# A change to a kernel

A Trainium2 kernel in raw Bass. Each change is traced through the code before it is run; then its result is given, and at the end why.

## The inputs

From the reference program:

~~~python
D_MODEL = 1024
BATCH = 1
SEQ = 256
DEPTH = 2
GRID_W = 64
CTX_LEN = 256
N_MIXERS = 3
N_MOD = 9
FFN_HIDDEN = 256 * ((8 * D_MODEL + 767) // 768)
FFN_RESIDUAL = 0.5
DN_HEAD_DIM = 128
DN_HEADS = D_MODEL // DN_HEAD_DIM
DN_CONV = 5
DN_CHUNK = 64
SWA_HEAD_DIM = 64
SWA_HEADS = D_MODEL // SWA_HEAD_DIM
SWA_KV_HEADS = SWA_HEADS // 4
WINDOW = 128
ATTN_BLOCK = 128
RET_HEADS = 4
RET_QK_DIM = D_MODEL // RET_HEADS
RET_V_DIM = 2 * RET_QK_DIM
RET_CHUNK = 128
ROPE_BASE = 10000.0
EPS = 1e-6
DEPTH_2 = 1
MEM_LEN = 256
NEG_INF = -1e30
CONV_DIM = D_MODEL
CONV_KERNEL = 31
SSD_INNER = 2 * D_MODEL
SSD_HEAD_DIM = 64
SSD_HEADS = SSD_INNER // SSD_HEAD_DIM
SSD_GROUPS = 4
SSD_STATE = 128
SSD_CONV = 4
SSD_CHUNK = 128
SSD_XBC = SSD_INNER + 2 * SSD_GROUPS * SSD_STATE
ATTN_HEADS = 16
ATTN_KV_HEADS = 4
ATTN_HEAD_DIM = 64
ATTN_DIM = ATTN_HEADS * ATTN_HEAD_DIM
ATTN_KV_DIM = ATTN_KV_HEADS * ATTN_HEAD_DIM
ATTN_WINDOW = 128
REL_BUCKETS = 32
REL_MAX_DIST = 128
XATTN_HEADS = 4
def setup_inputs(seed=0):
    out = dict(first_inputs(seed))
    for name, value in second_inputs(seed + 1).items():
        if name != "x":
            out[name + "_2"] = value
    return out
def setup_inputs(seed=0):
    import zlib
    import numpy as np
    out = dict(_drawn_inputs(seed))
    spreads = {}
    factors = {'norm_g': 5.744,
     'dn_o_gain': 8.0,
     'swa_q_gain': 8.0,
     'swa_k_gain': 8.0,
     'swa_sink': 8.0,
     'rel_table_2': 28.777,
     'norm_mix_2': 4.604,
     'gate_bias_2': 31.88,
     'conv_dw_b_2': 31.827,
     'conv_ln_g_2': 39.525,
     'conv_ln_b_2': 184.73,
     'ssd_conv_b_2': 32.759,
     'ssd_D_2': 200.0,
     'ssd_norm_g_2': 30.564,
     'attn_q_norm_2': 8.0,
     'attn_k_norm_2': 8.0,
     'attn_sinks_2': 200.0,
     'norm_xattn_2': 8.0,
     'norm_mem_2': 8.0,
     'xattn_q_norm_2': 8.0,
     'xattn_k_norm_2': 8.0,
     'norm_mlp_2': 14.176}
    for name, (base, spread) in spreads.items():
        noise = np.random.default_rng([zlib.crc32(name.encode()), seed]).standard_normal(out[name].shape)
        drawn = base * np.exp(spread * noise) if base else spread * noise
        out[name] = __import__('jax').numpy.asarray(drawn.astype(out[name].dtype))
    for name, factor in factors.items():
        out[name] = (out[name] * factor).astype(out[name].dtype)
    return out
~~~

## The kernel

This version passes the check below. Parts that the changes do not touch are left out, as marked.

~~~python
from contextlib import ExitStack
import concourse.bass as bass
from concourse import mybir
F32 = mybir.dt.float32
F32R = mybir.dt.float32r
ACT = mybir.ActivationFunctionType
ALU = mybir.AluOpType
AX_X = mybir.AxisListType.X
P = 128
D = 1024
KT = D // P
CTX, LAT = 256, 256
TOK = CTX + LAT
FFN = 2816
FT = FFN // P
# ... lines 16 to 18 left out
LANDS, SLOTS = 3, 4
# ... lines 20 to 27 left out
class Progress:
    def __init__(self, sem, steps, counted):
        self.sem, self.steps, self.counted, self.count = sem, steps, counted, 0
    def mark(self, *names):
        self.count += 1
        for name in names:
            assert self.steps.setdefault(name, self.count) == self.count, f"two steps are called {name}"
        return self.sem, 1
    def after(self, *name):
        if name not in self.steps:
            assert not self.counted, f"nothing makes {name}"
            return self.sem, 1
        return self.sem, self.steps[name]
class Feed:
    def __init__(self, plan):
# ... lines 43 to 49 stand in the diff
    def ahead(self, stream, tiles):
        return min(self.base[stream] + tiles // UNIT + SLOTS, len(self.source))
PACKS = {
    "cond_pack": [("cond", (8, 2)), ("ada_b", (288,)), ("norm_g", (96,)), ("ident", (128,)), ("sel", (8,)), ("eps", (1,)),
                  ("ones", (128,)), ("norm_mem", (8,))],
    "pack": [("until", (2, 128)), ("behind", (2, 128)), ("sel64", (2,)), ("rot", (128,)),
             ("dn_conv", (24, 5)), ("dn_dt_bias", (64,)), ("dn_a_log", (64,)), ("dn_o_gain", (1,)),
             ("swa_gains", (2,)), ("swa_sink", (16,)), ("eps_width", (1,)), ("eps_xattn", (1,)),
             ("norm_mix", (8,)), ("gate_bias", (24,)), ("conv_dw_w", (8, 31)), ("conv_dw_b", (8,)), ("conv_ln_g", (8,)),
             ("conv_ln_b", (8,)), ("ssd_conv_w", (24, 4)), ("ssd_conv_b", (24,)), ("ssd_dt_bias", (64,)),
# ... lines 60 to 69 stand in the diff
        n *= s
    return n
class Kit:
    def __init__(self, nc, ctx, dram, steps, counted):
        self.nc, self.dram, self.counted = nc, dram, counted
        sem = lambda name: ctx.enter_context(nc.semaphore(name))
        self.PE, self.AC, self.DV, self.PO = (
            Progress(sem(name), steps.setdefault(name, {}), counted)
            for name in ("pe_done", "act_done", "dve_done", "pool_done"))
        self.landed = [sem(f"weights_landed_{n}") for n in range(LANDS)]
        self.ada_landed = [sem(f"ada_landed_{n}") for n in range(ADA_FIRST)]
        self.row_landed = [sem(f"ada_rows_landed_{n}") for n in range(ROW_LANDS)]
# ... lines 82 to 88 stand in the diff
        self.WH, self.WL = (f(n, SLOTS, 1024, dtype=F32R) for n in ("weights_hi", "weights_lo"))
        self.B = [ctx.enter_context(nc.psum_tensor(f"bank{b}", [P, BANK], F32)) for b in range(4)]
        self.upper = ctx.enter_context(nc.psum_tensor("upper_banks", [P, 4 * BANK], F32))
# ... lines 92 to 100 left out
            self.C[name] = t
        self.cond32 = f("cond32", KT, 32)
        self.mod, self.scale, self.gate = f("mod", 288), f("scale", 2, 3, 16), f("gate", 2, 3, 16)
# ... lines 104 to 110 stand in the diff
        assert end <= self.region_end, f"{name} ends {end - self.region_end} bytes past the region"
        return self.nc.alloc_sbuf_tensor_at(name, [P, *shape], dtype, offset=self.region + offset)
    def places(self):
        at = self.at
        r = lambda name, kb, *shape: at(name, int(kb * KB), *shape, dtype=F32R)
        f = lambda name, kb, *shape: at(name, int(kb * KB), *shape)
        self.n_hi, self.n_lo = r("normed_hi", 0, KT, TOK), r("normed_lo", 16, KT, TOK)
# ... lines 118 to 120 left out
        self.sil, self.sq = f("silus", 120, 2, TOK), f("squares", 120, 2, TOK)
        self.ada = [f(f"ada_first{u}", 32 + 8 * u, 2048) for u in range(ADA_FIRST)]
        self.row = [f(f"ada_rows{n}", at, D) for n, at in enumerate((128, 135.5, 139.5, 143.5))]
        self.row_out = f("ada_products", 124, D)
# ... lines 125 to 130 stand in the diff
        self.dg = {n: f("dn_" + n, 133 + .25 * m, 64) for m, n in enumerate(("g", "beta", "gc", "eg_neg", "ekd", "ea"))}
        self.o_hi, self.o_lo = r("dn_o_hi", 32, KT, TOK), r("dn_o_lo", 48, KT, TOK)
        self.level = f("dn_level", 126, 2 * SMALL + 1, BLK)
# ... lines 134 to 136 left out
        self.qkt, self.qg, self.Y = [one("qkt2", 136)] + two("qkt", 0), [one("qg2", 140)] + two("qg", 8), one("y", 24)
# ... lines 138 to 140 left out
        self.p6 = f("dn_p6", 129.5, CHUNKS, 64)
        self.vtok = [f(f"dn_vtok{p}", 96 + 2 * p, CHUNKS, P) for p in range(2)]
        self.at_, self.ps, self.wt = two("at", 104), one("ps", 112), one("wt", 116)
        self.vnew, self.vnd, self.S = ([f(f"dn_{n}{d}", 120 + m + .5 * d, P) for d in range(2)] for m, n in enumerate(("vnew", "vnd", "state")))
# ... lines 145 to 166 left out
        self.cme, self.st = f("ssd_cme", 10, 3, 2, P), f("ssd_st", 15, 2, P)
# ... lines 168 to 177 left out
def feed_act(k, act, limit):
    F = k.F
    while F.hi_made < limit:
        u = F.hi_made
        act.wait_ge(k.landed[u % LANDS], 16 * (u // LANDS + 1))
        if u >= SLOTS:
            act.wait_ge(*k.PE.after("unit used", u - SLOTS))
        k.nc.scalar.activation(k.WH[:, u % SLOTS, :], k.W[:, u % LANDS, :], ACT.Copy).then_inc(*k.AC.mark(("unit hi", u)))
        F.hi_made += 1
def feed_pool(k, pool, limit):
    F = k.F
    while F.lo_made < limit:
        u = F.lo_made
        pool.wait_ge(*k.AC.after("unit hi", u))
        k.nc.gpsimd.tensor_tensor(k.WL[:, u % SLOTS, :], k.W[:, u % LANDS, :], k.WH[:, u % SLOTS, :].bitcast(F32),
                                  ALU.subtract).then_inc(*k.PO.mark(("unit lo", u)))
        F.lo_made += 1
def three(nc, out, lhs, rhs, start, stop):
    (lh, ll), (rh, rl) = lhs, rhs
    nc.tensor.matmul(out, ll, rh, start=start, stop=False, skip_group_check=True)
    nc.tensor.matmul(out, lh, rl, start=False, stop=False, skip_group_check=True)
    return nc.tensor.matmul(out, lh, rh, start=False, stop=stop, skip_group_check=True)
def tile_parts(k, pe, stream, tile, width=P):
    per = 1024 // width
    u, at = k.F.base[stream] + tile // per, tile % per * width
# ... lines 203 to 205 left out
def linear(k, pe, st, stream, n_tiles, depth, x, tokens, freed, ready=None, first=1, beside=None, banks=4):
# ... lines 207 to 210 left out
        mm = three(nc, k.B[n % banks][:, 0:tokens], w, x(d), d == 0, d == depth - 1)
# ... lines 212 to 218 left out
    def begin(n):
# ... lines 220 to 237 left out
def half_tokens(c):
    return slice(c * CTX, (c + 1) * CTX)
def linear_halves(k, pe, st, stream, n_tiles, depth, x, freed, norm, beside=None):
# ... lines 241 to 244 left out
        mm = three(nc, k.B[n][:, half_tokens(c)], w, [a[:, half_tokens(c)] for a in x(d)], d == 0 and c == 0, d == depth - 1)
# ... lines 246 to 252 left out
    def begin(n):
# ... lines 254 to 293 left out
LATE = {"norm01": (KT - 1,), "norm02": (KT - 2, KT - 1), "norm10": (KT - 1,), "norm11": (KT - 1,)}
# ... lines 295 to 301 left out
        for at in (2 * c, 2 * c + 1):
# ... lines 303 to 309 left out
    for at in (2 * c, 2 * c + 1):
        mm = k.nc.tensor.transpose(ck(k.B[5], at), k.rr[:, at:at + 1].to_broadcast([P, P]), k.C["ident"])
    mm.then_inc(*k.PE.mark((norm, "spread", c)))
def out_halves_pe(k, pe, st, stream, depth, x, freed, ready, norm, first=1):
    late = LATE[norm]
    linear(k, pe, st, stream, late[0], depth, x, TOK, freed, ready, first=first)
# ... lines 316 to 325 left out
    for at, (n, c, d) in enumerate(back):
# ... lines 327 to 336 left out
    mm = three(k.nc, late_bank(k, norm, n, c), w, [a[:, half_tokens(c)] for a in x(d)], d == 0 and n == LATE[norm][0], d == depth - 1)
# ... lines 338 to 344 left out
def late_act(k, act, norm, stream, parts):
    late, base = LATE[norm], k.F.base[stream]
    rms = lambda c: slice(2 * c, 2 * c + 2)
    def square(n, c):
# ... lines 349 to 351 left out
        k.nc.scalar.activation(k.sq[:, n % 2, half_tokens(c)], k.X[:, n, half_tokens(c)], ACT.Square).then_inc(*k.AC.mark((norm, "sq", n, c)))
    def root(c):
        act.wait_ge(*k.PE.after(norm, "stat", c))
        sums = k.B[4][:].rearrange("p (c t) -> p c t", t=P)[:, rms(c), 0]
# ... lines 356 to 361 stand in the diff
    k.nc.scalar.activation(k.rms[:, 95:96], k.C["eps"], ACT.Sqrt)
    for n in late:
# ... lines 364 to 376 left out
def scaled_at(k, d):
    return k.B[6 + d % 2][:, 0:CTX]
# ... lines 379 to 383 left out
def late_dve(k, dve, st, norm, gate, parts):
# ... lines 385 to 401 left out
    def low(d, c):
        dve.wait_ge(*k.AC.after(norm, "hi", d, c))
        nc.vector.scalar_tensor_tensor(k.n_lo[:, d, half_tokens(c)], scaled_at(k, d), parts[c][3](d),
                                       k.n_hi[:, d, half_tokens(c)].bitcast(F32), ALU.add, ALU.subtract).then_inc(*k.DV.mark((norm, "lo", d, c)))
# ... lines 406 to 440 left out
        mm = nc.tensor.matmul(k.B[7][:, 8 * m:8 * m + 8], k.pieces[:, m * P:(m + 1) * P], k.C["sel"], start=True, stop=True)
# ... lines 442 to 449 left out
def ada_dve(k, dve, u):
# ... lines 451 to 454 left out
    dve.wait_ge(*k.PE.after("ada turned", u))
    at = slice(16 * v, 16 * v + 16)
    by_tile = lambda t: t.rearrange("p (j m c) -> p m j c", j=4, m=2)
    nc.vector.tensor_tensor(by_tile(k.mod[:, at]), k.B[7][:, 0:16].rearrange("p (m j c) -> p m j c", m=2, j=4),
                            by_tile(k.C["ada_b"][:, at]), ALU.add).then_inc(*k.DV.mark(("ada mod", v)))
# ... lines 460 to 462 left out
def ada_whole_dve(k, dve, v):
    nc = k.nc
    l, n, j = v // 9, v % 9 // 3, v % 3
    if j:
        dve.wait_ge(*k.DV.after("ada mod", v))
        m = k.mod[:, 16 * v:16 * v + 16]
        if j == 1:
            g = k.C["norm_g"][:, (l * 3 + n) * 16:(l * 3 + n + 1) * 16]
            nc.vector.scalar_tensor_tensor(k.scale[:, l, n, :], m, 1.0, g, ALU.add, ALU.mult).then_inc(*k.DV.mark(("ada scale", l, n)))
# ... lines 472 to 478 stand in the diff
def rows_pe(k, pe, st):
    for c in range(2):
# ... lines 481 to 484 left out
def rows_dma(k, act, st, p):
    a, b = ROWS[st]
    first = a if p == 0 else min(rows_until(st, p - 2) + ROW_LANDS - 1 if p >= 2 else a + ROW_LANDS - 1, b)
    if st == "mlp00" and p == 0:
        act.wait_ge(k.v_stored, 16)
    for r in range(first, min(rows_until(st, p - 1) + ROW_LANDS - 1 if p else a + ROW_LANDS - 1, b)):
        if r - ROWS_FIRST >= ROW_LANDS:
            act.wait_ge(*k.DV.after("ada row", r - ROW_LANDS))
        act.dma_start(k.row[r % ROW_LANDS][:], k.dram["w_ada_rows"][r - ROWS_FIRST]).then_inc(k.row_landed[r % ROW_LANDS], 16)
# ... lines 494 to 509 left out
def busy_pe(k, n, bank=6):
# ... lines 511 to 518 left out
        if not last and st not in QUIET:
# ... lines 520 to 533 left out
    s, bank = k.sqs[:, 0:tokens], k.B[SUM_BANK.get(st, 7)][:, 0:tokens]
# ... lines 535 to 537 left out
def rms_act(k, act, st, tokens, bank=4):
    act.wait_ge(*k.PE.after(st, "stat", KT - 1))
    n = tokens // P
    sums = k.B[bank][:].rearrange("p (c t) -> p c t", t=P)[:, 0:n, 0]
    k.nc.scalar.activation(k.rms[:, 0:n], sums, ACT.Sqrt, scale=1.0 / D, bias=k.C["eps"]).then_inc(*k.AC.mark((st, "rms")))
QUIET = ("norm00", "norm xattn")
def spread_pe(k, pe, st, tokens, bank=5):
    if st not in QUIET:
# ... lines 546 to 548 left out
        mm = k.nc.tensor.transpose(k.B[bank][:, c * P:(c + 1) * P], k.rr[:, c:c + 1].to_broadcast([P, P]), k.C["ident"])
    mm.then_inc(*k.PE.mark((st, "spread")))
    if st not in QUIET:
        busy_pe(k, BUSY[tokens])
BUSY = {TOK: 7, LAT: 4}
def norm_act(k, act, st, work, hi, parts, beside=lambda d: None):
    for d in range(KT):
        beside(d)
        for n, (a, b, scale, shift) in enumerate(parts):
            act.wait_ge(*k.DV.after(st, "scaled", d, n))
            k.nc.scalar.activation(hi(d)[:, a:b], work(d)[:, a:b], ACT.Identity,
                                   bias=shift(d) if shift else 0.0).then_inc(*k.AC.mark((st, "hi", d, n)))
# ... lines 561 to 564 left out
def norm_scaled_dve(k, dve, st, d, src, work, parts, bank=5):
# ... lines 566 to 570 left out
def norm_low_dve(k, dve, st, d, work, hi, lo, parts):
    for n, (a, b, scale, shift) in enumerate(parts):
        dve.wait_ge(*k.AC.after(st, "hi", d, n))
        k.nc.vector.scalar_tensor_tensor(lo(d)[:, a:b], work(d)[:, a:b], shift(d), hi(d)[:, a:b].bitcast(F32), ALU.add,
                                         ALU.subtract).then_inc(*k.DV.mark(*([(st, "lo", d)] if n == len(parts) - 1 else [])))
# ... lines 576 to 580 left out
        if d and st in MODULATED:
# ... lines 582 to 585 left out
def norm_pool(k, pool, st, work, hi, lo):
    if st in MODULATED:
        pool.wait_ge(*k.DV.after(st, "lo", KT - 1))
        return
    for d in range(KT):
        pool.wait_ge(*k.AC.after(st, "hi", d, 0))
        k.nc.gpsimd.tensor_tensor(lo(d), work(d), hi(d).bitcast(F32), ALU.subtract).then_inc(*k.PO.mark((st, "lo", d)))
def modulated(k, l, n, first=0):
    col = lambda c: lambda d: k.scale[:, l, n, 2 * d + c:2 * d + c + 1]
    shift = lambda c: lambda d: k.mod[:, ((l * 9 + n * 3) * KT + d) * 2 + c:((l * 9 + n * 3) * KT + d) * 2 + c + 1]
# ... lines 596 to 601 stand in the diff
    def beside(n):
# ... lines 603 to 614 stand in the diff
            act.wait_ge(*k.PE.after(st, "acc", n))
            if p >= 2:
                act.wait_ge(*k.DV.after(st, "lo", p - 2))
            nc.scalar.activation(k.sil[:, p % 2, 0:tokens], k.B[n % 4][:, 0:tokens], ACT.Silu).then_inc(*k.AC.mark((st, "silu", p)))
        else:
            act.wait_ge(*k.DV.after(st, "raw", p))
# ... lines 621 to 629 stand in the diff
        nc.vector.tensor_tensor(s, s, k.B[(2 * p + 1) % 4][:, 0:tokens], ALU.mult).then_inc(*k.DV.mark((st, "raw", p)))
        dve.wait_ge(*k.AC.after(st, "hi", p))
# ... lines 632 to 643 stand in the diff
    return lambda d: k.DV.after(up, "lo", max(d, FT - 3)) if d in (0, FT - 2, FT - 1) else None
def out_pe(k, pe, st, stream, depth, x, tokens, freed, ready, stat=None, first=1, beside=None, late=False):
    def after(n):
        if beside is not None:
            beside(n)
    linear(k, pe, st, stream, KT, depth, x, tokens, freed, ready, first=first, beside=after)
    if stat and not late:
        sums_pe(k, pe, stat, tokens)
def out_act(k, act, st, stream, depth, tokens, stat=None, first=1):
# ... lines 653 to 656 left out
def out_dve(k, dve, st, tokens, gate=None, stat=None):
    nc = k.nc
    first = TOK - tokens
    tiles = LATE[stat][0] if stat in LATE else KT
# ... lines 661 to 684 left out
def delta_pe(k, pe):
    nc, st = k.nc, "dn"
# ... lines 687 to 691 left out
    def beside(n):
# ... lines 693 to 730 left out
    nc, st = k.nc, "dn"
    B, dg, tmp = k.B, k.dg, k.ab_tmp
# ... lines 733 to 794 left out
    nc, st = k.nc, "dn"
    B, dg, tmp, C = k.B, k.dg, k.ab_tmp, k.C
# ... lines 797 to 843 left out
        mm = k.nc.tensor.matmul(ck(bank, c), lhs[:, c, :], rhs[:, c, :], start=True, stop=True)
# ... lines 845 to 860 left out
        mm = k.nc.tensor.matmul(bank[to, c * 64:c * 64 + 64], lhs(c), rhs(c), start=True, stop=True)
# ... lines 862 to 864 left out
        mm = k.nc.tensor.transpose(ck(bank, c), src(c), k.C["ident"])
# ... lines 866 to 882 left out
    for bank, rhs, name, d in ((k.B[6], kh, "kk", 0), (k.B[7], qh, "kq", 1)):
# ... lines 884 to 928 left out
        mm = nc.tensor.matmul(ck(k.B[2 + d], c), k.Y[d][:, c, :], k.vtok[i % 2][:, c, :], start=c == 0, stop=True,
                              skip_group_check=True)
# ... lines 931 to 961 left out
        mm = k.nc.tensor.matmul(k.B[5][:, 256 + 64 * c:320 + 64 * c], ck(k.osq, c), k.C["ones"][:, 0:64], start=True, stop=True)
# ... lines 963 to 969 left out
        levels, after = i < DN_HEADS, i + 1 < DN_HEADS
# ... lines 971 to 1055 left out
    nc, B, dg = k.nc, k.B, k.dg
# ... lines 1057 to 1084 left out
        at = slice(4 * (i + 1 - n), 4 * (i + 1))
# ... lines 1086 to 1088 left out
        levels, after = i < DN_HEADS, i + 1 < DN_HEADS
# ... lines 1090 to 1168 left out
def heads_dve(k, dve):
    nc, B, dg, C = k.nc, k.B, k.dg, k.C
    w4 = lambda t: flat(t[:])
    per_chunk = lambda t, c, d, i: column(t, (c * 2 + d) * 8 + i)
    def sums(i, s, d):
# ... lines 1174 to 1200 left out
        levels, after = i < DN_HEADS, i + 1 < DN_HEADS
# ... lines 1202 to 1249 left out
    for half in range(2):
# ... lines 1251 to 1257 left out
    for half in range(2):
        at = slice(16 * half, 16 * half + 16)
# ... lines 1260 to 1274 left out
        self.st, self.q, self.keys, self.v, (self.o_hi, self.o_lo) = st, q, keys, v, o
        self.sc, self.pt, self.cols = sc, pt, cols
        self.n_tokens, self.first, self.blocks = n_tokens, first, blocks
# ... lines 1278 to 1285 left out
        mm = k.nc.tensor.matmul(k.B[bank][:, at + 2 * c:at + 2 * c + 2], k.sq[:, n % 2, c * P:(c + 1) * P], sel,
                                start=True, stop=True)
# ... lines 1288 to 1295 left out
def window_project_pe(k, pe, w, norm, before):
    nc, st, x = k.nc, w.st, w.x
# ... lines 1298 to 1346 left out
    def beside(n):
# ... lines 1348 to 1377 left out
    st = w.st
# ... lines 1379 to 1384 left out
def window_project_act(k, act, w):
    nc, st = k.nc, w.st
# ... lines 1387 to 1397 left out
    def root(name, n, at, width):
        act.wait_ge(*k.PE.after(st, name + " stat", 1 if name == "k" else n))
        scale, eps = (1.0 / HEAD, "eps") if name == "k" else (1.0, "eps_width")
        nc.scalar.activation(k.rms[:, at:at + width], k.B[4][:, at:at + width], ACT.Sqrt, scale=scale,
                             bias=k.C[eps]).then_inc(*k.AC.mark((st, name + " rms", n)))
# ... lines 1403 to 1430 left out
    nc, st, C = k.nc, w.st, k.C
# ... lines 1432 to 1441 left out
        for bank in (6, 7):
# ... lines 1443 to 1467 left out
    n, st = KT - 1, w.st
    roped_dve(k, dve, st, "q", n, w.q[:, n, :], 6)
    at = query_inverse(n)
# ... lines 1471 to 1481 left out
    nc, st = k.nc, w.st
# ... lines 1483 to 1547 left out
    nc, st = k.nc, w.st
    nm, sums, es, tot, rt, sk = ([w.cols[:, p, m, :] for p in range(2)] for m in range(6))
# ... lines 1550 to 1598 left out
    nc, st = k.nc, w.st
    nm, sums, es, tot, rt, sk = ([w.cols[:, p, m, :] for p in range(2)] for m in range(6))
# ... lines 1601 to 1682 left out
    for at in range(KT):
# ... lines 1684 to 1722 left out
def gates_act(k, act):
    for n in range(24):
        feed_act(k, act, k.F.ahead("w_gate", (n + 1) * KT))
        act.wait_ge(*k.PE.after("gates", "acc", n))
        k.nc.scalar.activation(k.gates[:, n, :], k.B[n % 4][:, 0:LAT], ACT.Sigmoid,
                               bias=k.C["gate_bias"][:, n:n + 1]).then_inc(*k.AC.mark(("gates", "ev", n)))
# ... lines 1729 to 1748 left out
    nc.vector.tensor_tensor(k.merged[:, n, :], k.merged[:, n, :], bank, ALU.add).then_inc(*k.DV.mark((st, "add", n)))
def beside_pe(k, pe, j):
    n = j % KT
    stream, st, hi, lo = ("w_attn_out", "attn out", k.o2_hi, k.o2_lo) if j < KT else ("w_conv_out", "conv out", k.cv_hi, k.cv_lo)
# ... lines 1753 to 1761 left out
        mm = three(k.nc, k.B[2][:, 0:LAT], tile_parts(k, pe, stream, t), (hi[:, d, :], lo[:, d, :]), d == 0, d == KT - 1)
    mm.then_inc(*k.PE.mark(("unit used", k.F.unit(stream, t)), (st, "acc", n)))
def beside_dve(k, dve, j):
    bank = k.B[2][:, 0:LAT]
# ... lines 1766 to 1780 left out
def xbc_pe(k, pe):
    nc = k.nc
    def beside(n):
# ... lines 1784 to 1811 left out
        mm = three(nc, k.B[5][:, 256:256 + LAT], tile_parts(k, pe, "w_dt", d), both2(k)(d), d == 0, d == KT - 1)
# ... lines 1813 to 1816 left out
    at = d // 2 % 2 * LAT
# ... lines 1818 to 1827 left out
        mm = k.nc.tensor.transpose(k.B[4 - j % 2][:, blk(c)], k.xbc[:, j, blk(c)], k.C["ident"])
# ... lines 1829 to 1832 left out
        mm = k.nc.tensor.transpose(ck(k.B[j % 2], x), k.sg["cs"][:, col:col + 1].to_broadcast([P, P]), k.C["ident"])
# ... lines 1834 to 1845 left out
def xbc_act(k, act):
# ... lines 1847 to 1850 left out
    for n in range(24):
# ... lines 1852 to 1873 left out
        if 13 <= n < 17:
            for d in (2 * n - 26, 2 * n - 25):
                act.wait_ge(*k.DV.after("ln", "normed", d))
                nc.scalar.activation(k.cv[:, d, :], k.cv[:, d, :], ACT.Silu, scale=k.C["conv_ln_g"][:, d:d + 1],
                                     bias=k.C["conv_ln_b"][:, d:d + 1]).then_inc(*k.AC.mark(("ln", "silu", d)))
# ... lines 1879 to 2098 left out
def ssd_out_dve(k, dve):
# ... lines 2100 to 2102 left out
    def low(t):
        dve.wait_ge(*k.AC.after("ssd", "y hi", t))
        nc.vector.tensor_tensor(k.y_lo[:, t, :], k.xbc[:, t, :], k.y_hi[:, t, :].bitcast(F32), ALU.subtract).then_inc(*k.DV.mark(("ssd", "y lo", t)))
# ... lines 2106 to 2147 left out
def mix_pe(k, pe):
    out_pe(k, pe, "mix", "w_mix", KT, both2(k), LAT, lambda n: k.DV.after("mix", "ev", n - 4) if n >= 4 else k.AC.after("cross k", "ev", 4 + n),
           lambda d: k.PO.after("merged", "lo", d), stat="norm xattn", first=4, late=True,
           beside=lambda n: cross_stat_pe(k, pe, "cross k", n + 2) if n in (4, 5) else None)
# ... lines 2152 to 2187 left out
def cross_q_root_act(k, act, h):
    at = cross_inverse(h, 0)
    act.wait_ge(*k.PE.after("cross q", "stat", 2 * h + 1))
    k.nc.scalar.activation(k.rms[:, at:at + 2], k.B[7][:, at - 16:at - 14], ACT.Sqrt,
                           bias=k.C["eps_xattn"]).then_inc(*k.AC.mark(("cross q", "rms", h)))
# ... lines 2193 to 2275 left out
def cross_heads_act(k, act):
    nc = k.nc
    mx, nm, sums, rt = (k.xcols[:, n, :] for n in range(4))
# ... lines 2279 to 2298 left out
def cross_heads_dve(k, dve):
    nc = k.nc
    mx, nm, sums, rt = (k.xcols[:, n, :] for n in range(4))
# ... lines 2302 to 2350 left out
def mlp2_dve(k, dve):
    nc = k.nc
    def low(n):
        dve.wait_ge(*k.AC.after("up2", "hi", n))
        nc.vector.tensor_tensor(k.mh_lo[:, n, :], k.square[:, n % 4, :], k.mh_hi[:, n, :].bitcast(F32), ALU.subtract).then_inc(*k.DV.mark(("up2", "lo", n)))
# ... lines 2356 to 2364 left out
MLPS = {"mlp00": ("norm00", "up00", "down00", 0, 0, TOK, "norm01"),
# ... lines 2366 to 2373 left out
def hidden(k, tokens):
    if tokens == TOK:
        return (lambda p: k.hid_hi[:, p, :], lambda p: k.hid_lo[:, p, :])
    return (lambda p: k.hid1_hi[:, p, :], lambda p: k.hid1_lo[:, p, :])
def mlp_pe(k, pe, st):
    norm, up, down, l, n, tokens, after = MLPS[st]
# ... lines 2380 to 2385 stand in the diff
    else:
        out_pe(k, pe, st + " down", *rest, tokens, down_freed(k, st, st + " down"), down_ready(k, st), stat=after)
# ... lines 2388 to 2404 stand in the diff
        e, d = t // KT, t % KT
        wv = tile_parts(k, pe, "w_xv", t, 512)
# ... lines 2407 to 2410 left out
        if t % 2:
            mm.then_inc(*k.PE.mark(("unit used", k.F.base["w_xv"] + t // 2), *([("early v", e)] if d == KT - 1 else [])))
# ... lines 2413 to 2480 left out
def start_beside_act(k, act):
    def beside(d):
# ... lines 2483 to 2639 left out
def pool_program(k, pool):
    norm = lambda st, where: norm_pool(k, pool, st, *where[1:])
    first, lat, second = first_norm(k, TOK), first_norm(k, LAT), second_norm(k)
# ... lines 2643 to 2668 left out
def sp_program(k, sp, out):
    F, dram = k.F, k.dram
    def load(u):
        if u >= LANDS:
            sp.wait_ge(*k.PO.after("unit lo", u - LANDS))
        sp.dma_start(k.W[:, u % LANDS, :], F.source[u]).then_inc(k.landed[u % LANDS], 16)
    def values_out():
        sp.wait_ge(*k.AC.after("early v", 1, 1))
        sp.dma_start(values, k.early_v[:]).then_inc(k.v_stored, 16)
    def values_in():
        sp.wait_ge(k.v_stored, 16)
        sp.wait_ge(*k.PE.after("ssd out", "acc", KT - 1))
        sp.dma_start(k.xv[:], values).then_inc(k.v_loaded, 16)
    def level():
# ... lines 2683 to 2689 stand in the diff
        sp.wait_ge(*k.DV.after("norm11", "ev", KT - 1, 1))
        for t, name in ((k.bucket[0:BUCKETS, :], "late_bucket"), (k.rel[0:BUCKETS, :], "late_rel_table")):
            sp.dma_start(t, dram[name]).then_inc(k.rel_landed, 16)
# ... lines 2693 to 2698 stand in the diff
            F.base["w_swa_out"] + 4: lambda: band_rows_sp(k, sp, skew),
            F.base["w_swa_out"] + 6: lambda: band_shift_sp(k, sp, skew), F.base["w_conv_out"] + 6: mem,
            F.base["w_up00"] + 6: values_out, F.base["w_xq"] + 1: values_in}
    sp.dma_start(k.C["cond_pack"][:], dram["cond_pack"]).then_inc(k.cond_landed, 16)
    load(0)
    for h in range(2):
        sp.dma_start(k.early_mem[:, 4 * h:4 * h + 4, :], dram["late_mem"][:, 4 * h:4 * h + 4, :]).then_inc(k.early_mem_landed[h], 16)
# ... lines 2706 to 2710 left out
    sp.dma_start(k.X[:], dram["tokens"]).then_inc(k.tokens_landed, 16)
# ... lines 2712 to 2717 left out
    for u in range(9, len(F.source)):
        if u == 3 * UNIT:
# ... lines 2720 to 2725 stand in the diff
        sp.dma_start(out[:, n, :], k.X[:, n, CTX:TOK]).then_inc(k.stored, 16)
    sp.wait_ge(k.stored, 16 * KT)
# ... lines 2728 to 2748 left out
def pack(t, name, w):
    import numpy as np
    depth, n, first = w.shape[0] // P, w.shape[1] // P, FIRST.get(name, 1)
# ... lines 2752 to 2757 stand in the diff
    return np.concatenate([w[:, a:a + width].reshape(KT // per, per, P, width).transpose(0, 2, 1, 3).reshape(-1, P, 1024)
                           for a in range(0, w.shape[1], width)])
# ... lines 2760 to 2809 left out
def layout_first(I, c, t):
    import numpy as np
    two = lambda a: np.stack([a, a], -1)
    ada = I["ada_w"][0].reshape(4, 2, P, 9, 4, 256).transpose(3, 0, 2, 1, 4, 5)
    t["w_ada"] = ada[[ada_vector(0), ada_vector(4)]].reshape(ADA_FIRST, P, 2048)
    t["w_ada_rows"] = I["ada_w"].transpose(0, 2, 1).reshape(144, P, D)[ROWS_FIRST:]
    for l in range(2):
# ... lines 2817 to 2822 stand in the diff
    wq = I["swa_w_qkv"][0]
    order = np.concatenate([np.arange(h * HEAD, (h + 1) * HEAD) for h in Q_HEADS])
# ... lines 2825 to 2837 left out
def layout_second(I, c, t):
    import numpy as np
    I = {n[:-2]: (a if n in ("mem_2", "rel_table_2") else a[0]) for n, a in I.items() if n.endswith("_2")}
# ... lines 2841 to 2872 left out
def kernel(**inputs):
# ... lines 2874 to 2878 left out
    for counted in (False, True):
        nc = bacc.Bacc("TRN2", target_bir_lowering=False, num_devices=1, dynamic_dma_scratch_size=1024)
        dram = {n: nc.dram_tensor(n, list(a.shape), F32, kind="ExternalInput").ap() for n, a in arrays.items()}
# ... lines 2882 to 2885 left out
~~~

## The check

Each version is built for the chip and then run in the instruction-level simulator with its race detector on. The run must end, and the outputs must be finite and agree with the reference within bounds. A version can fail by a data race, a semaphore race, a deadlock, NaN or inf, wrong values, a read of memory that it has not written, or a refusal by the build. The simulator fills memory that was never written with NaN and refuses most reads of bytes that still belong to an earlier tile. The race detector takes semaphore waits and drains, with what follows from them, as order. Queue order serves between TensorE's matmuls and transposes, except in the row-tile case below; on another engine it does not order a compute instruction's write after an earlier compute instruction's read, whatever the distance. It also counts as data races, when nothing orders them, two engines on one PSUM bank and 32-partition quadrant, reads included; two matmuls from different row tiles of one tiling mode into one bank and quadrant; and two Pool instructions in which different Q7 cores both read or both write the same 16 partitions, the cores being counted from each operand's start partition. A wait on an engine's compute instruction covers its earlier compute instructions. Most reads of SBUF or PSUM bytes last written under another tensor's name are refused, padding included.

## Change 1, to the kernel above

~~~diff
--- before.py
+++ after.py
@@ -43,7 +43,7 @@
         self.base, self.source = {}, []
         for name, w in plan:
             self.base[name] = len(self.source)
-            self.source += [w[u] for u in range(w.shape[0])]
+            self.source += [w[u] for u in range(len(w) if isinstance(w, list) else w.shape[0])]
         self.hi_made = self.lo_made = 0
     def unit(self, stream, tile):
         return self.base[stream] + tile // UNIT
@@ -60,10 +60,15 @@
              ("ssd_a_log", (64,)), ("ssd_d", (16,)), ("ssd_norm_g", (16,)), ("attn_gains", (2,)), ("attn_sinks", (16,)),
              ("norm_xattn", (8,)), ("xattn_gains", (4,)), ("norm_mlp", (8,))],
 }
-STREAMS = ["w_xv", "w_up00", "w_down00", "w_dn", "w_dn_out", "w_up01", "w_down01", "w_up10", "w_down10",
+STREAMS = ["w_xv", "w_up00", "w_down00", "w_dn", "w_dn_out", "w_up01", "w_down01", "w_up10", "w_wino", "w_down10",
            "w_swa_k", "w_swa_v", "w_swa_q", "w_swa_out", "w_up11", "w_down11",
            "w_glu", "w_gate", "w_k", "w_v", "w_q", "w_z", "w_dt", "w_xbc", "w_attn_out", "w_conv_out", "w_ssd_out", "w_xk", "w_mix",
            "w_xq", "w_xo", "w_mlp_up", "w_mlp_down"]
+GROUPED, PLAIN = 9, 4
+BLOCKS = {"p1": (False, 0), "p2": (False, 1), "p4": (False, 3), "p5": (True, 0), "p6": (True, 1), "p7": (True, 2), "p3": (True, 3)}
+WINO = [(b, g - 1 if b == "p4" else g) for g in range(GROUPED) for b in ("p1", "p4", "p6", "p2", "p7", "p5", "p3") if b != "p4" or g]
+WINO.append(("p4", GROUPED - 1))
+SUM_OF = {0: (2, 3), 2: (0, 2), 1: (0, None), 3: (1, None)}
 def size_of(shape):
     n = 1
     for s in shape:
@@ -82,7 +87,7 @@
         self.tokens_landed, self.cond_landed, self.pack_landed = sem("tokens_landed"), sem("cond_landed"), sem("pack_landed")
         self.level_landed, self.rope_landed, self.rel_landed = sem("level_landed"), sem("rope_landed"), sem("rel_landed")
         self.mem_landed, self.skewed, self.stored = sem("mem_landed"), sem("skewed"), sem("stored")
-        self.early_mem_landed, self.v_stored, self.v_loaded = [sem(f"early_mem_landed_{h}") for h in range(2)], sem("v_stored"), sem("v_loaded")
+        self.early_mem_landed, self.v_stored, self.v_loaded, self.sum_begun, self.sum_added = [sem(f"early_mem_landed_{h}") for h in range(2)], sem("v_stored"), sem("v_loaded"), [sem(f"sum_begun_{m}") for m in range(4)], [sem(f"sum_added_{m}") for m in range(4)]
         f = lambda name, *shape, dtype=F32: ctx.enter_context(nc.sbuf_tensor(name, [P, *shape], dtype))
         self.X = f("residual", KT, TOK)
         self.W = f("weights_landing", LANDS, 1024)
@@ -104,7 +109,9 @@
         self.rms, self.rr, self.mem_r = f("rms", 96), f("rr", 96), f("mem_r", 2)
         self.region = -(-nc.sbuf_base // 32) * 32
         self.region_end = nc.sbuf_top
-        self.F = Feed([(n, dram[n]) for n in STREAMS])
+        self.sums = nc.dram_tensor(f"sums{int(counted)}", [4, GROUPED, P, 1024], F32, kind="Internal").ap()
+        sources = {"w_wino": [self.sums[BLOCKS[b][1], g] if BLOCKS[b][0] else dram["w_quarters"][BLOCKS[b][1], g] for b, g in WINO]}
+        self.F = Feed([(n, sources[n] if n in sources else dram[n]) for n in STREAMS])
         self.places()
     def at(self, name, offset, *shape, dtype=F32):
         end = self.region + offset + 4 * size_of(shape)
@@ -125,6 +132,9 @@
         self.pieces = f("ada_pieces", 132, 256)
         self.early_sq, self.early_mem, self.early_v = f("early_squares", 0, KT, LAT), f("early_mem", 96, KT, LAT), f("early_v", 135.5, 2, D)
         self.em_hi, self.em_lo = r("early_mem_hi", 104, KT, LAT), r("early_mem_lo", 112, KT, LAT)
+        self.x32, self.t32 = f("tokens32", 60, KT, TOK), [f(f"mixes32_{m}", 116 - 4 * m, 4, LAT) for m in range(4)]
+        self.w_first, self.w_u = f("wino_first", 116, 2, LAT), f("wino_u", 118, 2, LAT)
+        self.t_hi, self.t_lo = r("mixes_hi", 126.5, 3, 4, LAT), r("mixes_lo", 138.5, 3, 4, LAT)
         self.qkv, self.z, self.convs = f("dn_qkv", 32, 24, TOK), f("dn_z", 80, KT, TOK), f("dn_convs", 96, 4, TOK)
         self.abt, self.ab_tmp = f("dn_abt", 104, TOK), f("dn_ab_tmp", 106, 4, 64)
         self.sq4, self.norms = f("dn_squares", 108, 4, TOK), f("dn_norms", 116, 4, TOK)
@@ -356,6 +366,9 @@
         k.nc.scalar.activation(k.rms[:, rms(c)], sums, ACT.Sqrt, scale=1.0 / D, bias=k.C["eps"]).then_inc(*k.AC.mark((norm, "rms", c)))
     def high(d, c):
         act.wait_ge(*k.DV.after(norm, "scaled", d, c))
+        if norm == "norm10":
+            k.nc.scalar.activation(k.x32[:, d, half_tokens(c)], scaled_at(k, d), ACT.Identity,
+                                   bias=parts[c][3](d)).then_inc(*k.AC.mark((norm, "x32", d, c)))
         k.nc.scalar.activation(k.n_hi[:, d, half_tokens(c)], scaled_at(k, d), ACT.Identity,
                                bias=parts[c][3](d)).then_inc(*k.AC.mark((norm, "hi", d, c)))
     feed_act(k, act, base + 2)
@@ -472,7 +485,7 @@
         else:
             nc.vector.tensor_scalar(k.gate[:, l, n, :], m, 1.0 if n == 1 else 0.5, None, ALU.mult).then_inc(*k.DV.mark(("ada gate", l, n)))
 ROWS_FIRST = 2 * KT
-ROWS = {"mlp00": (16, 64), "mlp01": (64, 104), "mlp10": (104, 144)}
+ROWS = {"mlp00": (16, 80), "mlp01": (80, 144)}
 def rows_until(st, p):
     a, b = ROWS[st]
     return a + (b - a) * (p + 1) // FT
@@ -596,6 +609,8 @@
     return [(a - first, b - first, col(c), shift(c)) for c, (a, b) in enumerate(((0, CTX), (CTX, TOK))) if b > first]
 def gated(k, l, n):
     return lambda d, c: k.gate[:, l, n, 2 * d + c:2 * d + c + 1]
+def up_tiles(st):
+    return 2 * (PLAIN if st == "mlp10" else FT)
 def up_freed(k, st):
     return lambda n: (k.AC.after("early v", n // 2, n % 2) if st == "mlp00" else None) if n < 4 else (k.DV.after(st, "raw", (n - 4) // 2) if n % 2 else k.AC.after(st, "silu", (n - 4) // 2))
 def up_pe(k, pe, st, stream, x, tokens):
@@ -603,12 +618,12 @@
         if n == 0 and st in ROWS:
             rows_pe(k, pe, st)
     if MLPS[st][0] in LATE:
-        linear_halves(k, pe, st, stream, 2 * FT, KT, x, up_freed(k, st), MLPS[st][0], beside)
+        linear_halves(k, pe, st, stream, up_tiles(st), KT, x, up_freed(k, st), MLPS[st][0], beside)
     else:
         linear(k, pe, st, stream, 2 * FT, KT, x, tokens, up_freed(k, st), norm_ready(k, MLPS[st][0]), first=2, beside=beside)
 def up_act(k, act, st, stream, tokens, hi):
     nc = k.nc
-    for n in range(2 * FT):
+    for n in range(up_tiles(st)):
         p = n // 2
         feed_act(k, act, k.F.ahead(stream, max(n + 1, 2) * KT))
         if n % 2 == 0:
@@ -621,9 +636,11 @@
             nc.scalar.activation(hi(p), k.sil[:, p % 2, 0:tokens], ACT.Copy).then_inc(*k.AC.mark((st, "hi", p)))
         if n % 2 and st in ROWS:
             rows_dma(k, act, st, p)
+        if n == 0 and st == "mlp10":
+            mixes_act(k, act)
 def up_dve(k, dve, st, tokens, hi, lo):
     nc = k.nc
-    for p in range(FT):
+    for p in range(up_tiles(st) // 2):
         s = k.sil[:, p % 2, 0:tokens]
         dve.wait_ge(*k.PE.after(st, "acc", 2 * p + 1))
         dve.wait_ge(*k.AC.after(st, "silu", p))
@@ -632,12 +649,180 @@
         nc.vector.tensor_tensor(lo(p), s, hi(p).bitcast(F32), ALU.subtract).then_inc(*k.DV.mark((st, "lo", p)))
         if st in ROWS:
             rows_dve(k, dve, st, p)
+def bank_of(k, name, j):
+    return k.B[{"X": 4, "Y": 6, "Z": 0, "V": 2}[name] + j][:, 0:LAT]
+def beside_of(k, name, j):
+    return k.B[{"X": 4, "Y": 6, "Z": 0, "V": 2}[name] + j][:, LAT:2 * LAT]
+def wino_operand(k, b, d):
+    if b in ("p1", "p2"):
+        at = d if b == "p1" else 4 + d
+        return k.n_hi[:, at, 0:CTX], k.n_lo[:, at, 0:CTX]
+    if b == "p3":
+        return k.n_hi[:, 4 + d, CTX:TOK], k.n_lo[:, 4 + d, CTX:TOK]
+    if b == "p4":
+        return k.n_hi[:, d, CTX:TOK], k.n_lo[:, d, CTX:TOK]
+    m = {"p5": 0, "p6": 1, "p7": 2}[b]
+    return k.t_hi[:, m, d, :], k.t_lo[:, m, d, :]
+def wino_pe(k, pe):
+    F = k.F
+    into = {"p1": "X", "p2": "X", "p6": "Y", "p5": "Y", "p7": "Z", "p4": "Z", "p3": "V"}
+    first = ("p1", "p6", "p7", "p3")
+    mixed = {"p5": 0, "p6": 1, "p7": 2, "p4": 3}
+    for m, (b, g) in enumerate(WINO):
+        u = F.base["w_wino"] + m
+        pe.wait_ge(*k.PO.after("unit lo", u))
+        if b in mixed and g == 0:
+            pe.wait_ge(*k.PO.after("mix", "lo", mixed[b]))
+        for j in range(2):
+            if b == "p1" and g:
+                pe.wait_ge(*k.AC.after("wino", "silu ctx", g - 1, j))
+            if b == "p6" and g:
+                pe.wait_ge(*k.DV.after("wino", "w", g - 1, j))
+            if b == "p7":
+                pe.wait_ge(*(k.DV.after("wino", "b ctx", g - 1, j) if g else k.DV.after("mlp10", "raw", 2) if j else k.AC.after("mlp10", "silu", 2)))
+            if b == "p3":
+                pe.wait_ge(*(k.AC.after("wino", "silu lat", g - 1, j) if g else k.DV.after("mlp10", "raw", 3) if j else k.AC.after("mlp10", "silu", 3)))
+            if b == "p2":
+                pe.wait_ge(*k.AC.after("wino", "copy", g, j))
+            if b == "p5":
+                pe.wait_ge(*k.DV.after("wino", "u", g, j))
+            if b == "p4":
+                pe.wait_ge(*k.DV.after("wino", "b lat", g, j))
+            for d in range(4):
+                at = (4 * j + d) * P
+                w = k.WH[:, u % SLOTS, at:at + P], k.WL[:, u % SLOTS, at:at + P]
+                mm = three(k.nc, bank_of(k, into[b], j), w, wino_operand(k, b, d), b in first and d == 0, d == 3)
+            mm.then_inc(*k.PE.mark(("wino", b, g, j), *([("unit used", u)] if j else [])))
+def wino_act(k, act):
+    nc, F = k.nc, k.F
+    hi = hidden(k, TOK)[0]
+    base = F.base["w_wino"]
+    nc.scalar.activation(k.n_hi[:, 0:4, CTX:TOK], k.t32[3][:], ACT.Copy).then_inc(*k.AC.mark(("mix", "hi", 3)))
+    for m, (b, g) in enumerate(WINO):
+        feed_act(k, act, min(base + m + SLOTS, len(F.source)))
+        for j in range(2):
+            if b == "p1" and g:
+                wino_lat_act(k, act, g - 1, j)
+            if b == "p1":
+                act.wait_ge(*k.PE.after("wino", "p1", g, j))
+                act.wait_ge(*(k.DV.after("wino", "a lat", g - 1, j) if g else k.PO.after("mix", "lo", 0)))
+                nc.scalar.activation(k.w_first[:, j, :], bank_of(k, "X", j), ACT.Copy).then_inc(*k.AC.mark(("wino", "copy", g, j)))
+            if b == "p6" and g:
+                wino_high_act(k, act, hi, g - 1, j)
+            if b == "p2":
+                act.wait_ge(*k.PE.after("wino", "p2", g, j))
+                act.wait_ge(*k.DV.after("mlp10", "lo", PLAIN + 2 * g + j - 2))
+                nc.scalar.activation(k.sil[:, j, 0:CTX], bank_of(k, "X", j), ACT.Silu).then_inc(*k.AC.mark(("wino", "silu ctx", g, j)))
+    for j in range(2):
+        wino_lat_act(k, act, GROUPED - 1, j)
+    for j in range(2):
+        wino_high_act(k, act, hi, GROUPED - 1, j)
+def wino_lat_act(k, act, g, j):
+    act.wait_ge(*k.DV.after("wino", "a lat", g, j))
+    k.nc.scalar.activation(k.sil[:, j, CTX:TOK], bank_of(k, "V", j), ACT.Silu).then_inc(*k.AC.mark(("wino", "silu lat", g, j)))
+def wino_high_act(k, act, hi, g, j):
+    p = PLAIN + 2 * g + j
+    act.wait_ge(*k.DV.after("mlp10", "raw", p))
+    k.nc.scalar.activation(hi(p), k.sil[:, j, :], ACT.Copy).then_inc(*k.AC.mark(("mlp10", "hi", p)))
+def mixes_act(k, act):
+    for m in range(3):
+        act.wait_ge(*k.DV.after("mix", m))
+        k.nc.scalar.activation(k.t_hi[:, m], k.t32[m][:], ACT.Copy).then_inc(*k.AC.mark(("mix", "hi", m)))
+def mixes_dve(k, dve):
+    nc = k.nc
+    x = lambda half, c: k.x32[:, 4 * half:4 * half + 4, half_tokens(c)]
+    dve.wait_ge(*k.AC.after("norm10", "x32", KT - 1, 1))
+    for m, (a, b) in enumerate(((x(0, 1), x(0, 0)), (x(1, 1), k.t32[0][:]), (x(1, 1), x(0, 1)), (k.t32[1][:], x(1, 0)))):
+        if m in (1, 3):
+            dve.wait_ge(*k.DV.after("mix", m // 2))
+        nc.vector.tensor_tensor(k.t32[m][:], a, b, ALU.subtract).then_inc(*k.DV.mark(("mix", m)))
+def wino_dve(k, dve):
+    nc = k.nc
+    hi, lo = hidden(k, TOK)
+    def both(out, a, b, *name):
+        nc.vector.tensor_tensor(out, a, b, ALU.subtract).then_inc(*k.DV.mark(("wino", *name)))
+    def context(g, j):
+        p = PLAIN + 2 * g + j
+        dve.wait_ge(*k.PE.after("wino", "p4", g, j))
+        both(beside_of(k, "Z", j), k.w_u[:, j, :], bank_of(k, "Z", j), "b ctx", g, j)
+        s = k.sil[:, j, :]
+        dve.wait_ge(*k.AC.after("wino", "silu lat", g, j))
+        nc.vector.tensor_tensor(s[:, CTX:TOK], s[:, CTX:TOK], beside_of(k, "V", j), ALU.mult).then_inc(*k.DV.mark(("wino", "raw lat", g, j)))
+        dve.wait_ge(*k.DV.after("wino", "b ctx", g, j))
+        nc.vector.tensor_tensor(s[:, 0:CTX], s[:, 0:CTX], beside_of(k, "Z", j), ALU.mult).then_inc(*k.DV.mark(("mlp10", "raw", p)))
+    def low(g, j):
+        p = PLAIN + 2 * g + j
+        dve.wait_ge(*k.AC.after("mlp10", "hi", p))
+        nc.vector.tensor_tensor(lo(p), k.sil[:, j, :], hi(p).bitcast(F32), ALU.subtract).then_inc(*k.DV.mark(("mlp10", "lo", p)))
+    for g in range(GROUPED):
+        for j in range(2):
+            if g:
+                context(g - 1, j)
+        for j in range(2):
+            dve.wait_ge(*k.PE.after("wino", "p6", g, j))
+            dve.wait_ge(*k.AC.after("wino", "copy", g, j))
+            if g:
+                dve.wait_ge(*k.DV.after("mlp10", "raw", PLAIN + 2 * g - 2 + j))
+            both(k.w_u[:, j, :], bank_of(k, "Y", j), k.w_first[:, j, :], "u", g, j)
+        for j in range(2):
+            if g:
+                low(g - 1, j)
+        for j in range(2):
+            dve.wait_ge(*k.PE.after("wino", "p5", g, j))
+            both(k.w_first[:, j, :], bank_of(k, "Y", j), k.w_first[:, j, :], "w", g, j)
+        for j in range(2):
+            dve.wait_ge(*k.DV.after("wino", "w", g, j))
+            both(beside_of(k, "V", j), k.w_first[:, j, :], bank_of(k, "Z", j), "b lat", g, j)
+        for j in range(2):
+            dve.wait_ge(*k.PE.after("wino", "p3", g, j))
+            both(bank_of(k, "V", j), bank_of(k, "V", j), k.w_first[:, j, :], "a lat", g, j)
+    for j in range(2):
+        context(GROUPED - 1, j)
+    for j in range(2):
+        low(GROUPED - 1, j)
+def wino_pool(k, pool):
+    F = k.F
+    def low(m, lo):
+        pool.wait_ge(*k.AC.after("mix", "hi", m))
+        hi = k.t_hi[:, m] if m < 3 else k.n_hi[:, 0:4, CTX:TOK]
+        k.nc.gpsimd.tensor_tensor(lo, k.t32[m][:], hi.bitcast(F32), ALU.subtract).then_inc(*k.PO.mark(("mix", "lo", m)))
+    feed_pool(k, pool, F.base["w_up10"] + 5)
+    for m in range(3):
+        low(m, k.t_lo[:, m])
+    feed_pool(k, pool, F.base["w_wino"] + SLOTS)
+    low(3, k.n_lo[:, 0:4, CTX:TOK])
+    feed_pool(k, pool, F.base["w_down10"] + SLOTS)
+def add_pool(k, pool, stream, sums, every):
+    F = k.F
+    at = F.base[stream]
+    for m in sums:
+        pool.wait_ge(k.sum_begun[m], 16 * GROUPED)
+    if sums == (3,):
+        pool.wait_ge(k.sum_added[1], 16 * GROUPED)
+    todo = [(m, g) for m in sums for g in range(GROUPED)]
+    for n, (m, g) in enumerate(todo):
+        feed_pool(k, pool, at + n)
+        add_one(k, pool, m, g)
+def add_one(k, pool, m, g):
+    of = k.sums[m // 2, g] if SUM_OF[m][1] is None else k.dram["w_quarters"][SUM_OF[m][1], g]
+    pool.dma_start(k.sums[m, g], of, accum_op=ALU.add, max_dma_last_dim=8192).then_inc(k.sum_added[m], 16)
+def up01_pool(k, pool):
+    F = k.F
+    feed_pool(k, pool, F.base["w_up01"] + 10)
+    pool.wait_ge(k.sum_begun[1], 16 * GROUPED)
+    pool.wait_ge(k.sum_added[0], 16 * GROUPED)
+    for g in range(GROUPED):
+        feed_pool(k, pool, F.base["w_up01"] + 10 + 2 * g)
+        add_one(k, pool, 1, g)
+    up_pool(k, pool, "w_up01")
 def up_pool(k, pool, stream):
     feed_pool(k, pool, k.F.ahead(stream, 2 * FT * KT))
 def down_freed(k, up, st):
     def freed(n):
         if n >= 4:
             return k.DV.after(st, "ev", n - 4)
+        if up == "mlp10":
+            return k.DV.after(up, "raw", FT - 2 + n % 2)
         return k.DV.after(up, "raw", FT - 2 + n // 2) if n % 2 else k.AC.after(up, "silu", FT - 2 + n // 2)
     return freed
 def down_ready(k, up):
@@ -2380,6 +2565,8 @@
     a = TOK - tokens
     hi, lo = hidden(k, tokens)
     up_pe(k, pe, st, "w_" + up, lambda d: (k.n_hi[:, d, a:TOK], k.n_lo[:, d, a:TOK]), tokens)
+    if st == "mlp10":
+        wino_pe(k, pe)
     rest = ("w_" + down, FT, lambda d: (hi(d), lo(d)))
     if after in LATE:
         out_halves_pe(k, pe, st + " down", *rest, down_freed(k, st, st + " down"), down_ready(k, st), after)
@@ -2388,17 +2575,30 @@
 def mlp_act(k, act, st):
     norm, up, down, l, n, tokens, after = MLPS[st]
     up_act(k, act, st, "w_" + up, tokens, hidden(k, tokens)[0])
+    if st == "mlp10":
+        wino_act(k, act)
     out_act(k, act, st + " down", "w_" + down, FT, tokens, stat=after)
 def mlp_dve(k, dve, st):
     norm, up, down, l, n, tokens, after = MLPS[st]
     hi, lo = hidden(k, tokens)
+    if st == "mlp10":
+        mixes_dve(k, dve)
     up_dve(k, dve, st, tokens, hi, lo)
+    if st == "mlp10":
+        wino_dve(k, dve)
     out_dve(k, dve, st + " down", tokens, gated(k, l, n), after)
 def mlp_pool(k, pool, st, between=None):
     norm, up, down, l, n, tokens, after = MLPS[st]
-    up_pool(k, pool, "w_" + up)
-    if between is not None:
-        between()
+    if st == "mlp10":
+        wino_pool(k, pool)
+    elif st == "mlp01":
+        up01_pool(k, pool)
+    else:
+        up_pool(k, pool, "w_" + up)
+    if st == "mlp00":
+        add_pool(k, pool, "w_" + down, (0, 2), 9)
+    if st == "mlp01":
+        add_pool(k, pool, "w_" + down, (3,), 3)
     out_pool(k, pool, "w_" + down, FT)
 def early_v_pe(k, pe, tiles):
     for t in tiles:
@@ -2683,7 +2883,7 @@
         sp.wait_ge(*k.DV.after("ada mod", ROWS["mlp00"][1] // KT - 1))
         sp.dma_start(k.level[:], dram["late_level"]).then_inc(k.level_landed, 16)
     def rope():
-        sp.wait_ge(*k.DV.after("ada mod", ROWS["mlp10"][1] // KT - 1))
+        sp.wait_ge(*k.PE.after("wino", "p4", GROUPED - 1, 1))
         sp.dma_start(k.rope[:], dram["late_rope"]).then_inc(k.rope_landed, 16)
         sp.dma_start(k.window[:], dram["late_window"]).then_inc(k.rope_landed, 16)
     def rel():
@@ -2693,6 +2893,7 @@
     def mem():
         sp.wait_ge(*k.PE.after("attn out", "acc", KT - 1))
         sp.dma_start(k.mem[:], dram["late_mem"]).then_inc(k.mem_landed, 16)
+    begin = {F.base["w_up00"] + 8 + n: (m, n % GROUPED) for n, m in enumerate((0,) * GROUPED + (2,) * GROUPED + (1,) * GROUPED + (3,) * GROUPED)}
     values = k.nc.dram_tensor(f"values{int(k.counted)}", [P, 2, D], F32, kind="Internal").ap()
     skew = k.nc.dram_tensor(f"skew{int(k.counted)}", [P, 16, 384], F32, kind="Internal").ap()
     late = {F.base["w_dn"] + 27: level, F.base["w_down10"] + 10: rope, F.base["w_swa_q"]: rel,
@@ -2720,6 +2921,12 @@
             sp.dma_start(k.C["pack"][:], dram["pack"]).then_inc(k.pack_landed, 16)
         if u in late:
             late[u]()
+        if u in begin:
+            m, g = begin[u]
+            sp.dma_start(k.sums[m, g], dram["w_quarters"][SUM_OF[m][0], g]).then_inc(k.sum_begun[m], 16)
+        if u == F.base["w_wino"]:
+            for m in range(4):
+                sp.wait_ge(k.sum_added[m], 16 * GROUPED)
         load(u)
     for n in range(KT):
         sp.wait_ge(*k.DV.after("down2", "ev", n))
@@ -2752,6 +2959,10 @@
     tiles = w.reshape(depth, P, n, P).transpose(2, 0, 1, 3)
     tiles = np.concatenate([tiles[:first].transpose(1, 0, 2, 3).reshape(-1, P, P), tiles[first:].reshape(-1, P, P)])
     t[name] = tiles.reshape(-1, UNIT, P, P).transpose(0, 2, 1, 3).reshape(-1, P, 1024)
+def quarters(w):
+    tiles = w.reshape(2, KT // 2, P, 2, FT, P)[:, :, :, :, PLAIN:]
+    tiles = tiles.reshape(2, KT // 2, P, 2, GROUPED, 2, P).transpose(3, 0, 4, 2, 5, 1, 6)
+    return tiles.reshape(4, GROUPED, P, 1024)
 def moving(w, width):
     import numpy as np
     per = 1024 // width
@@ -2817,6 +3028,8 @@
         for n in range(2):
             pack(t, f"w_up{l}{n}", I["ffn_w1"][l, n].reshape(D, 2, FT, P).transpose(0, 2, 1, 3).reshape(D, 2 * FFN))
             pack(t, f"w_down{l}{n}", I["ffn_w2"][l, n])
+    t["w_up10"] = t["w_up10"][:2 * PLAIN]
+    t["w_quarters"] = quarters(I["ffn_w1"][1, 0])
     dn = I["dn_w_in"][0]
     pack(t, "w_dn", np.concatenate([padded(dn[:, 4096:]), dn[:, :4096]], 1))
     pack(t, "w_dn_out", I["dn_w_out"][0])
~~~

### Trace

1. The hunks, in order.
- `Feed`: a stream may be a list of units.
- `STREAMS`, `WINO`, `BLOCKS`, `SUM_OF`: a stream `w_wino` of 9×7 = 63 units after `w_up10`.
- `Kit`: semaphores `sum_begun[4]`, `sum_added[4]`; DRAM `sums`.
- `places`: `x32` at 60 KB, `t32` at 104 to 120, `w_first` 116, `w_u` 118, `t_hi` 126.5, `t_lo` 138.5.
- `late_act`: an extra ACT write of `x32` for norm10.
- `ROWS`: 16 to 80 in mlp00, 80 to 144 in mlp01.
- `up_*`: mlp10 has 8 plain tiles and the new `mixes_*`, then `wino_*` on banks 0 to 7.
- Pool: `add_pool`, `up01_pool`; accumulating DMAs into `sums`.
- SP: the rope wait, the `begin` loads, a `sum_added` wait before `w_wino`.
- Layout: `quarters`; `w_up10` cut to 8 units.

2. Is the algebra right? `quarters` gives q0 = a/K0, q1 = a/K1, q2 = b/K0, q3 = b/K1. Write A11, A12 for ctx and A21, A22 for lat. The sums are s0 = q2+q3, s1 = q0+s0, s2 = q0+q2, s3 = q1+s1. The mixes are A21−A11, A22−m0, A22−A21 and m1−A12.
- u = p6−p1 and w = p6+p5−p1 = (A22−A21)q0 + A22(q2+q3).
- b lat = w−p7 = A21q2 + A22q3. a lat = p3−w = A21q0 + A22q1.
- b ctx = u−(p7+p4) = A11q2 + A12q3. ctx a = p1+p2.
All four are the wanted products. The unit layout `(4 * j + d) * P` matches the transpose in `quarters`.

3. Do the rows keep up at 64 per 22 steps? `rows_until("mlp00", 0)` = 16+64//22 = 18, and p=0 loads rows 16 to 18. At most 3 rows fall in a step, and each step has loaded up to `rows_until(p-1)+2`. A row waits for `r - 4`, which is at most `rows_until(p-1)-2` and was done in the step before. Vectors 9 to 11, for mlp10, come earlier than before. This closes.

4. DRAM sums. `begin` puts sum 0 at up00 units 8 to 16, sum 2 at 17 to 25, sum 1 at 26 to 34 and sum 3 at 35 to 43, all inside 44 units. `add_pool` waits `k.sum_begun[m], 16 * GROUPED`. Sum 1 waits `sum_added[0]`, and sum 3 waits `sum_added[1]`. SP waits all four before loading `w_wino`. The Trainium skill, on DMA, asks for the full count of the earlier DMA before an accumulate on the same bytes; these waits ask for all nine full counts. Accumulation is issued from Pool, as that page requires. No fault here.

5. Is SBUF reuse ordered? `t32[3]` is read by ACT with no wait of its own, but ACT has waited for `("mlp10","raw",3)`, after `mix 3` on the DVE. The overwrite of `n_hi[:, 0:4, CTX:TOK]` follows the same wait, and that `raw` waited PE acc 7, the last plain read. `w_first` over `t32[0]` waits `PO.after("mix","lo",0)` at g=0. Later `w_first` writes wait `a lat` of g−1. `w_u` is rewritten after `raw` of g−1, which follows `b ctx`, its reader. The placement of `hid_hi` and `hid_lo`, and much of the fixed space, stands in lines left out, so no total is formed.

6. PE order for one g: p1 (banks 4,5), p4 of g−1 (0,1), p6 (6,7), p2 (4,5), p7 (0,1), p5 (6,7), p3 (2,3). The units are fed by `feed_act` up to `base + m + SLOTS`, so the feed runs four ahead. For g=0, p1 waits the unit only; p2 waits `copy` 0, p5 waits `u` 0, and `u` waits p6 and `copy`. No cycle appears. In the middle (g=4), p4 of 3 waits `b lat` 3, which needs only p5 of 3. At the end p4 of 8 waits `b lat` 8, and `context(8, j)` follows it. No deadlock shows.

7. Is each bank held by one engine at a time? `beside_of` returns columns 256 to 511 of the same bank as `bank_of`: V is `B[2+j]`, Z is `B[j]`. The DVE writes `beside_of(k, "V", j)` in
`both(beside_of(k, "V", j), k.w_first[:, j, :], bank_of(k, "Z", j), "b lat", g, j)`.
The PE writes `bank_of(k, "V", j)` in p3 of the same g. These are the same 2 KiB bank and all four quadrants. Does anything order them?

8. Trip g=0, j=0. Before p3 the PE waits `AC.after("mlp10", "silu", 3)` and the unit's `unit lo`. Before that it waited `u` (0,0) and (0,1) for p5. The DVE order is u, u, w, w, b lat 0, b lat 1, then `dve.wait_ge(*k.PE.after("wino", "p3", g, j))` for `a lat`. So p3 waits nothing later than `u` on the DVE, and `b lat` lies after both `w`.
In the other direction, `b lat` waits only `w`, and `w` waits `("p5", g, j)`. The p3 wait comes after `b lat`. Could ACT or Pool carry the order? The p3 unit is fed at step m=2, and the ACT and Pool steps behind it wait nothing about `b lat` 0. No order exists.

9. Do the two meet in time as well? `w` for j=1 waits p5 j=1, whose matmuls come immediately before p3 j=0 in the PE queue. Two short DVE steps later `b lat` writes bank 2, while the PE's twelve p3 matmuls write it. If the p3 unit came late the two would still be unordered. The Trainium skill's PSUM page says two engines on one bank and quadrant collide even at disjoint columns. The check counts it as a race.

10. Middle trip, g=4: p3 waits `silu lat` 3, which waited `a lat` 3. That frees the previous trip only, and the pair with `b lat` 4 is open again. The same holds for g=8. Bank 3 with j=1 has the same gap.

11. Bank Z. p7 of g waits `DV.after("wino", "b ctx", g - 1, j)`. After `b ctx` the DVE still runs `raw lat` and then `raw`, which reads `beside_of(k, "Z", j)`. For g=1, j=0, does the PE have any wait reaching `raw` (0,0)? p1 waits `silu ctx` 0, p6 waits `w` 0, p2 waits `copy` 1; none is after it. The ACT step that waits `raw`, `wino_high_act`, follows `copy`. So p7's write and that read of bank 0 are unordered too. The read of `beside_of(k, "V", j)` by `raw lat` does close: p5 of the next g waits `u`, later on the DVE, before p3.

12. Other operands are legal: each DVE subtraction has at most one PSUM input, and Pool reads only SBUF. `accumulate without start` for p2, p5 and p4 adds onto columns whose bits p1, p6 and p7 set.

13. Weighing. The first fault met is p3 of g=0 against `b lat` of g=0 on banks 2 and 3: no wait in either direction, and an overlap in time is likely. The Z-bank read comes second, from g=1. Values, sums, rows and slots hold up. The forecast is a PSUM bank conflict, counted as a data race, in the first grouped trip.

Verdict before the run: it fails with a data race (chance of passing: 6 in 100).

### Result

The version failed with a data race.

~~~text
PsumBankConflict: PSUM bank conflict (core 0): DVE WRITE(bank2) and the earlier PE WRITE(bank2) both use PSUM bank 2, partitions 0-31, and nothing orders them: the earlier instruction is PE instruction #8337 and engine DVE is only synchronized with PE instructions through #8325.
Prior Instruction I-18061 :  PE Matmult out=[dt.float32@bank2_set:[[512, 128], [1, 256]]] in=[dt.float32r@normed_hi_49_set+3840:[[4096, 128], [1, 256]], dt.float32r@weights_hi_set+2432:[[4096, 128], [1, 128]]] start_tensor_calc=False stop_tensor_calc=True tile_size=(128, 128) tile_position=(0, 0)  update:S[pe_done]++1
Current Instruction I-32652 : DVE TensorTensor wait:S[dve_done]>=1265 out=[dt.float32@bank2_set+256:[[512, 128], [1, 256]]] in=[dt.float32@wino_first_81_set:[[512, 128], [1, 256]], dt.float32@bank0_set:[[512, 128], [1, 256]]] op=AluOpType.subtract  update:S[dve_done]++1
~~~

## Trying a fix

Steps 7 and 8 found this: PE #8337 closes the twelve p3 matmuls on bank2, #8325 is the p5 the DVE knows, and I-32652 is "b lat". "b lat" must wait for p3. Step 11's slip needs p7 to wait for "raw", not "b ctx".

~~~diff
--- before.py
+++ after.py
@@ -680,5 +680,5 @@
                 pe.wait_ge(*k.DV.after("wino", "w", g - 1, j))
             if b == "p7":
-                pe.wait_ge(*(k.DV.after("wino", "b ctx", g - 1, j) if g else k.DV.after("mlp10", "raw", 2) if j else k.AC.after("mlp10", "silu", 2)))
+                pe.wait_ge(*(k.DV.after("mlp10", "raw", PLAIN + 2 * g - 2 + j) if g else k.DV.after("mlp10", "raw", 2) if j else k.AC.after("mlp10", "silu", 2)))
             if b == "p3":
                 pe.wait_ge(*(k.AC.after("wino", "silu lat", g - 1, j) if g else k.DV.after("mlp10", "raw", 3) if j else k.AC.after("mlp10", "silu", 3)))
@@ -772,4 +772,5 @@
             both(k.w_first[:, j, :], bank_of(k, "Y", j), k.w_first[:, j, :], "w", g, j)
         for j in range(2):
+            dve.wait_ge(*k.PE.after("wino", "p3", g, j))
             dve.wait_ge(*k.DV.after("wino", "w", g, j))
             both(beside_of(k, "V", j), k.w_first[:, j, :], bank_of(k, "Z", j), "b lat", g, j)
~~~

"b lat" now follows p3 on banks 2 and 3; the next p3 follows p5, whose wait on "u" covers "raw lat". Banks 0 and 1 pass to p7 only after "raw". No cycle appears: p3 needs nothing from its own "b lat", and "raw" needs only p4, "silu lat" and "b ctx" of the trip before. The risk is a later fault, in the down projection or in places resting on left-out lines. Chance of passing: 82 in 100.

The patched version passed the check.

The run confirms that no fault remains that the check can see; the version was not run on a chip. The patch cures the reported pair with a wait in one of the two missing directions; `p3` could instead have waited for "b lat", so the "must" above is too strong. It gives up the overlap of "b lat" with `p3`, which one shared bank cannot allow. The older `p3` wait before "a lat" is now redundant. The `p7` wait closes a gap in the code that no run reported or tested alone.

## Why change 1 failed

The deciding rule is the PSUM page's: two engines need order per bank and quadrant, so disjoint columns do not separate them. Before the change the plain up products kept it on banks 0 to 3: from the fifth product on, `up_freed` names the ACT or DVE read of the product last made in the same bank, and results went to SBUF. The lines that wait on it are left out. A chip would be harmed when the accesses coincide: the page measures a TensorE write against a VectorE write raising the error.

The trace in hindsight. Steps 7 and 8 decided it, and step 9 placed it. The result settles the pair on bank 2; the trip is not named, so g=0 is likely only. Step 11's fault on banks 0 and 1 holds by the code alone. Step 5 left the hidden buffers and the space total to left-out lines; the passing run of the patched version settles them for the check.

To carry over. When the spare columns of a PSUM bank become scratch for another engine, check every write and read there against every other engine's access to the same quadrants of that bank, matmuls into its other columns included, in the same trip and the next.
